# One transformer block with compressed, causal and dilated attention and gated FFN

A Trainium2 kernel in Tile, and a series of changes to it. Each change is traced through the code, then its result is given.

The loop over `units` runs once per weight block: a DMA load, a split into F32R high and low parts on the Scalar, Vector and, for a few units, GPSIMD engines, matmuls into PSUM, and an evacuation. Attention items from `seq` ride on the same loop, one per unit from `FIRST_ITEM` = 9: `qk` at unit i, `sm` and `sm2` at i + 1, `tr` at i + 2, `te` at i + 3, and `pv` for each batch of three items. `Nsa` items hold causal heads, `Dil` items hold three-group dilated heads, and `t` selects the 128-row half of the queries. Scores go to the PSUM tile of tag "s", two banks with one buffer, so each item's first score matmul waits until the previous item's scores have been read. Slots of one tag are reused in code order, and waits between engines follow from the recorded accesses to each tile.

## The inputs

The reference program's inputs, by name, type and shape:

~~~text
x: float32 [1, 256, 1024]
g_mix: float32 [1, 1024]
w_in: float32 [1, 1024, 5656]
pe_cmp_k: float32 [1, 32, 64]
w_cmp_k1: float32 [1, 2048, 128]
w_cmp_k2: float32 [1, 128, 64]
pe_cmp_v: float32 [1, 32, 64]
w_cmp_v1: float32 [1, 2048, 128]
w_cmp_v2: float32 [1, 128, 64]
w_proj_nsa: float32 [1, 512, 1024]
w_proj_dil: float32 [1, 256, 1024]
w_out: float32 [1, 1024, 1024]
g_ffn: float32 [1, 1024]
w_up: float32 [1, 1024, 5632]
conv_w: float32 [1, 3, 2816]
conv_b: float32 [1, 2816]
w_down: float32 [1, 2816, 1024]
g_final: float32 [1024]
~~~

## The kernel

This version passes the check below. Parts that the changes do not touch are left out, as marked.

~~~python
from contextlib import ExitStack
import numpy as np
import concourse.bass as bass
import concourse.bacc as bacc
import concourse.masks as masks
import concourse.tile as tile
from concourse import mybir
from concourse.bass_utils import run_bass_kernel_spmd
F32 = mybir.dt.float32
F32R = mybir.dt.float32r
I32 = mybir.dt.int32
AF = mybir.ActivationFunctionType
OP = mybir.AluOpType
PSUM = bass.MemoryType.PSUM
S = 256
D = 1024
DFF = 2816
NF = DFF // 256
DIN = 5656
LAG = 2
FIRST_ITEM = 9
CHUNKS = (1, 1, 1, 1, 2, 2)
HALF = 1120
SHARED = {25: 1024, 26: 1024}
EPS = 1e-6
BIG = 1e30
UW = 2240
SLOPE_A = [float(s) for s in (2.0 ** (-8.0 * np.arange(1, 9) / 8)).astype(np.float32)]
SLOPE_B = [float(s) for s in (2.0 ** (-8.0 * np.arange(1, 13) / 12)).astype(np.float32)]
DIL = [((g, s), (g, s + 1)) for s in (0, 2) for g in range(3)]
INS = ["x", "g_mix", "w_in", "pe_cmp_k", "w_cmp_k1", "w_cmp_k2", "pe_cmp_v", "w_cmp_v1", "w_cmp_v2",
       "w_proj_nsa", "w_proj_dil", "w_out", "g_ffn", "w_up", "conv_w", "conv_b", "w_down", "g_final"]
def blocks(w):
    def kc(m, *rng):
        m = m.reshape(m.shape[0] // 128, 128, m.shape[1]).transpose(1, 0, 2)
        return np.concatenate([m[:, :, c0:c1] for c0, c1 in rng], axis=2)
    wi, wu, wd = w["w_in"][0], w["w_up"][0], w["w_down"][0]
    b = [kc(wi, (512, 768), (768, 896), (1024, 1152)), kc(wi, (896, 1024), (1152, 1304)), None, None]
    for i in range(2):
        b[2 + i] = kc(wi, *[(h * 64, h * 64 + 64) for h in (2 * i, 2 * i + 4, 2 * i + 1, 2 * i + 5)])
    for c in (1304, 2072):
        cols = [(c + (4 * g + s) * 64, c + (4 * g + s) * 64 + 64) for pair in DIL for g, s in pair]
        b += [kc(wi, *cols[i:i + 4]) for i in (0, 4, 8)]
    b[6:6] = [kc(w["w_cmp_v1"][0], (0, 128))]
    b[5:5] = [kc(w["w_cmp_k1"][0], (0, 128))]
    b += [kc(wi, (c, c + 256)) for c in range(2840, DIN, 256)]
    pn = w["w_proj_nsa"][0].reshape(2, 4, 64, D).transpose(1, 0, 2, 3).reshape(512, D)
    b += [kc(pn, (0, 512)), kc(w["w_proj_dil"][0], (0, D)), kc(pn, (512, 1024))]
    b += [kc(w["w_out"][0], (c, c + 256)) for c in range(0, D, 256)]
    for j in range(NF + LAG):
        if j < NF:
            b += [kc(wu, (c, c + 256)) for c in (j * 256, DFF + j * 256)]
        if j >= LAG:
            b.append(kc(wd[(j - LAG) * 256:(j - LAG + 1) * 256], (0, D)))
    return [m.reshape(128, -1) for m in b]
def small(w):
    def t(v):
        return v.reshape(-1, 128).T
    return np.concatenate([t(w["g_mix"]), t(w["g_ffn"]), t(w["conv_b"]), t(w["conv_w"]), t(w["pe_cmp_k"]),
                           t(w["pe_cmp_v"]), w["w_cmp_k2"][0], w["w_cmp_k2"][0], w["w_cmp_v2"][0]], axis=1)
def first_units(w):
    x = w["x"][0].T.reshape(8, 128, S).transpose(1, 0, 2)
    f = np.concatenate([x, blocks(w)[0].reshape(128, 8, 512)], axis=2)
    g = w["g_mix"].reshape(-1, 128).T
    out = [np.concatenate([f[:, 0, :512], g], axis=1), f[:, 0, 512:]] + [f[:, k] for k in range(1, 8)]
    return np.concatenate([c.reshape(-1) for c in out])
class Unit:
    def __init__(self, n, mm, evac=None, split=None, pre=None, o=0):
        self.n, self.mm, self.evac, self.split, self.pre, self.o = n, mm, evac, split, pre, o
        self.raw = self.hi = self.lo = None
def build(ctx, tc, a, out):
    nc = tc.nc
    V, A, P, T = nc.vector, nc.scalar, nc.gpsimd, nc.tensor
    const = ctx.enter_context(tc.tile_pool(name="const", bufs=1))
    wraw = ctx.enter_context(tc.tile_pool(name="wraw", bufs=3))
    wsp = ctx.enter_context(tc.tile_pool(name="wsp", bufs=3))
    ps = ctx.enter_context(tc.tile_pool(name="ps", bufs=2, space=PSUM))
    ctx.enter_context(tc.manual_schedule())
    def pd(shape, tag="d"):
        return ps.tile([128] + shape, F32, name="ps_" + tag, tag=tag, bufs=1 if tag == "s" else 2)
    xT = const.tile([128, 8, S], F32, name="xT")
    sm_ = const.tile([128, 328], F32, name="small")
    ident = const.tile([128, 128], F32, name="ident")
    masks.make_identity(nc, ident)
    cst = const.tile([128, 4], F32, name="cst")
# ... lines 86 to 90 left out
    def split_tiles(u):
        u.hi = wsp.tile([128, UW], F32R, name="whi", tag="hi")
        u.lo = wsp.tile([128, UW], F32R, name="wlo", tag="lo")
    def split_hi(u, c0=0, c1=None):
        c1 = c1 or u.n
        A.activation(u.hi[:, u.o + c0:u.o + c1], u.raw[:, c0:c1], AF.Copy)
    def split_lo(u, c0=0, c1=None, eng=None):
        c1 = c1 or u.n
        (eng or V).tensor_sub(u.lo[:, u.o + c0:u.o + c1], u.raw[:, c0:c1], u.hi.bitcast(F32)[:, u.o + c0:u.o + c1])
    def split_range(u, c0, c1):
        split_hi(u, c0, c1)
        split_lo(u, c0, c1)
    def hi_of(i):
        if 2 <= i < len(units):
            split_tiles(units[i])
            (units[i].split or (split_hi, split_lo))[0](units[i])
    def lo_of(i):
        if 2 <= i < len(units):
            if i == 27:
                split_lo(units[i], 1024, 2048, P)
                return
            if i in SHARED:
                split_lo(units[i], 0, SHARED[i])
                split_lo(units[i], SHARED[i], 2048, P)
                return
            if i == NFIRST + 1:
                split_lo(units[i], 0, 1024)
                split_lo(units[i], 1024, 2048)
                return
            (units[i].split or (split_hi, split_lo))[1](units[i])
    def load_range(u, c0, c1, q=None):
        (q or nc.sync).dma_start(u.raw[:, c0:c1], bass.AP(tensor=a["wts"].tensor, offset=a["wts"].offset + u.off + c0,
                                                          ap=[[u.n, 128], [1, c1 - c0]]))
    def load_unit(u):
        u.raw = wraw.tile([128, UW], F32, name="raw", tag="raw")
        load_range(u, 0, u.n)
    def parts(groups, w_stationary=True, start=True, stop=True):
        banks = set()
        kick = rt.pop("kick", None)
        if kick:
            (wh, _, xh, _), po = groups[0][2][0], groups[0][1]
            l, r = (wh, xh) if w_stationary else (xh, wh)
            po = pd([64], kick) if len(kick) == 1 else po[:, :64]
            T.matmul(po, l, r[:, :64], start=True, stop=True, skip_group_check=True)
        for (bank, po, ks) in groups:
            for (wh, wl, xh, xl) in ks:
                for x in (xh, xl):
                    l, r = (wh, x) if w_stationary else (x, wh)
                    T.matmul(po, l, r, start=start and bank not in banks, stop=False, skip_group_check=True)
                    banks.add(bank)
        for (bank, po, ks) in groups:
            for n, (wh, wl, xh, xl) in enumerate(ks):
                l, r = (wl, xh) if w_stationary else (xh, wl)
                T.matmul(po, l, r, start=False, stop=stop and n == len(ks) - 1, skip_group_check=True)
    def w3(u, k):
        n = u.n // k
        return (u.hi[:, u.o:u.o + u.n].rearrange("p (k c) -> p k c", k=k),
                u.lo[:, u.o:u.o + u.n].rearrange("p (k c) -> p k c", k=k))
    hTh = const.tile([128, 8, S], F32R, name="hTh")
    hTl = const.tile([128, 8, S], F32R, name="hTl")
    tiny = const.tile([128, 16], F32, name="tiny")
    G2, CB, peT = sm_[:, 8:16], sm_[:, 16:38], sm_[:, 104:136]
    w2k, w2v = sm_[:, 136:264], sm_[:, 264:328]
    def CW(w, t):
        return sm_[:, 38 + 22 * w + t:39 + 22 * w + t]
    def split_x(kt, x, g):
        A.activation(hTh[:, kt], x, AF.Copy, scale=g[:, kt:kt + 1])
        V.scalar_tensor_tensor(hTl[:, kt], x, g[:, kt:kt + 1], hTh.bitcast(F32)[:, kt],
                               op0=OP.mult, op1=OP.subtract)
    def mean_sq(acc, tag):
        p = pd([2], tag)
        for t in range(2):
            T.matmul(p[:, t:t + 1], acc[:, t * 128:(t + 1) * 128], inv_d, start=True, stop=True)
        return p
    def rstd_of(p, name):
        rs = tiny[:, 4:6]
        A.activation(rs, p, AF.Identity, bias=epsc)
        P.tensor_tensor(out=rs, in0=rs, in1=nhalf, op=OP.pow)
        return rs
    def rows_of(rs, name, tag):
        p = pd([S], tag)
        for t in range(2):
            T.matmul(p[:, t * 128:(t + 1) * 128], rs[:, t:t + 1].to_broadcast([128, 128]), ident,
                     start=True, stop=True)
        R = const.tile([128, S], F32, name=name)
        A.activation(R, p, AF.Copy)
        return R
    def bc(R, n):
        return R[:, None, :].to_broadcast([128, n, R.shape[-1]])
    st = ExitStack()
    att = st.enter_context(tc.tile_pool(name="att", bufs=1))
    gates = att.tile([128, 2, 24], F32, name="gates")
    qa = att.tile([128, 4, S], F32, name="qa", tag="qa")
    oah = att.tile([128, 4, S], F32R, name="oah")
    oal = att.tile([128, 4, S], F32R, name="oal")
    KH = att.tile([128, 2, 2, S], F32R, name="KH", tag="KH")
    KL = att.tile([128, 2, 2, S], F32R, name="KL", tag="KL")
    xn = [att.tile([128, D], F32, name="xn", tag=t, bufs=n) for t, n in (("E", 2), ("PT", 3))]
    scB = att.tile([128, 16], F32, name="scB")
    first = [att.tile([128, n * 768 + 8 * (t == "QS")], F32, name="first", tag=t)
             for n, t in zip(CHUNKS, ("QS", "MA", "qb", "MB", "kb", "vb"))]
    M = {}
    def mixer_tiles():
        M["QS"] = att.tile([128, 8, S], F32R, name="QS", tag="QS")
        for n in ("qb", "kb"):
            M[n] = att.tile([128, 6, S], F32, name=n, tag=n)
        M["vb"] = att.tile([128, 2, 3, 256], F32, name="vb", tag="vb")
    Vn = att.tile([128, 2, 280], F32, name="Vn")
    OB = {}
    rt = {}
    def mmT(u, tiles, k, xh, xl, tag="d"):
        p = pd([len(tiles), S], tag)
        wh, wl = w3(u, k)
        parts([(0, p[:, i], [(wh[:, kt, c * 128:c * 128 + 128], wl[:, kt, c * 128:c * 128 + 128], xh[:, kt], xl[:, kt])
                             for kt in range(k)]) for i, c in enumerate(tiles)])
        return p
    def mm_plain(u, tag="d"):
        u.p = mmT(u, [0, 1], 8, hTh, hTl, tag)
    def mm_chunks(chunks, hooks=(), order=(0, 1, 2)):
        def f(u):
# ... lines 211 to 214 left out
            for n in chunks:
                for q, o in enumerate(order):
                    l, r = ((wh, hTh), (wl, hTh), (wh, hTl))[o]
                    for i in range(2):
                        for kt in range(k0, k0 + n):
                            T.matmul(u.p[:, i], l[:, kt, i * 128:i * 128 + 128], r[:, kt],
                                     start=kt == 0 and i == 0 and q == 0, stop=kt == 7 and q == 2,
                                     skip_group_check=True)
                k0 += n
                if k0 in hk:
                    hk[k0]()
        return f
    def mm_nat(u, n):
        wh, wl = w3(u, 8)
        if 2 * n <= 512:
            p = pd([2, n])
            u.p = [p[:, 0], p[:, 1]]
        else:
            p = pd([2, 512], "s")
            u.p = [p[:, 0, :n], p[:, 1, :n]]
        parts([(t if 2 * n > 512 else 0, u.p[t],
                [(wh[:, kt], wl[:, kt], hTh[:, kt, t * 128:t * 128 + 128], hTl[:, kt, t * 128:t * 128 + 128])
                 for kt in range(8)]) for t in range(2)], False)
    xr = {}
    def xc_tile():
        xr["XC"] = att.tile([128, 4, 8, 65], F32R, name="XC", tag="MB")
        V.memset(xr["XC"].bitcast(F32)[:, :, :, 64], 0.0)
    def ev_cmp(u):
        R = rt["R"]
        t = att.tile([128, 2, 2, 128], F32, name="E", tag="E", bufs=2)
        f = att.tile([128, 4, 256], F32, name="PT", tag="PT", bufs=3)
# ... lines 246 to 258 left out
    def split_cmp(i):
        f, XC = xr["f"][:, 2 * i:2 * i + 2].rearrange("p a (c m) -> p a m c", m=8), xr["XC"][:, 2 * i:2 * i + 2]
        A.activation(XC[:, :, :, 0:32], f, AF.Copy)
        V.tensor_sub(XC[:, :, :, 32:64], f, XC.bitcast(F32)[:, :, :, 0:32])
# ... lines 263 to 280 left out
    def ev_k(to, lo, n=2, scale=None):
        def f(u):
            dst = M[to] if isinstance(to, str) else to
            if scale is None:
                V.tensor_tensor(out=dst[:, lo:lo + n], in0=u.p, in1=bc(rt["R"], n), op=OP.mult)
            else:
                V.scalar_tensor_tensor(dst[:, lo:lo + n], u.p, scale, bc(rt["R"], n), op0=OP.mult, op1=OP.mult)
        return f
# ... lines 289 to 299 left out
    def ev_ka(u):
        k = att.tile([128, 2, S], F32, name="E", tag="E", bufs=2)
        V.tensor_tensor(out=k, in0=u.p, in1=bc(rt["R"], 2), op=OP.mult)
        xr["k"] = k
        for g in range(2):
            A.activation(KH[g * 64:g * 64 + 64, g], k[g * 64:g * 64 + 64], AF.Copy)
    def split_keys():
        k = xr["k"]
        for g in range(2):
            h = slice(g * 64, g * 64 + 64)
            A.activation(KH[64 - g * 64:128 - g * 64, g], k[h], AF.Copy)
            V.tensor_sub(KL[h, g], k[h], KH.bitcast(F32)[h, g])
    units.append(Unit(2048, lambda u: None, ev_ka))
    def w1_parts(u, i):
        dst = (u.hi, u.lo)[i]
        r = u.raw[:, i * 1024:i * 1024 + 1024].rearrange("p (m c) -> p m c", m=8)
        return [x[:, :2048].rearrange("p (m h c) -> p m h c", m=8, h=2) for x in (dst, dst.bitcast(F32))] + [r]
    def w1_hi(u):
        for i in range(2):
            d, _, r = w1_parts(u, i)
            A.activation(d[:, :, 0], r, AF.Copy)
    def w1_lo(u):
        for i in range(2):
            d, h, r = w1_parts(u, i)
            V.tensor_sub(d[:, :, 1], r, h[:, :, 0])
# ... lines 325 to 335 left out
    def ev_v(u):
        for t in range(2):
            A.activation(Vn[:, t, :], u.p[t], AF.Copy, scale=rt["rs"][:, t:t + 1])
    def gates_of():
        A.activation(gates, Vn[:, :, 256:280], AF.Exp, scale=-1.0)
        V.tensor_scalar(gates, gates, 1.0, None, op0=OP.add)
        V.reciprocal(gates, gates)
# ... lines 343 to 352 left out
    def ev_qb(lo):
        def f(u):
            for i in range(2):
                V.scalar_tensor_tensor(M["qb"][:, lo + i], u.p[:, i], scB[:, lo + i:lo + i + 1], rt["R"],
                                       op0=OP.mult, op1=OP.mult)
        return f
# ... lines 359 to 366 left out
    def ev_vb(i):
        def f(u):
            for t in range(2):
                A.activation(M["vb"][:, t, i, :], u.p[t], AF.Copy, scale=rt["rs"][:, t:t + 1])
        return f
    for i in range(3):
        units.append(Unit(2048, lambda u: mm_nat(u, 256), ev_vb(i), o=32))
    ML = {}
    def ev_ml(i):
        def f(u):
            ab = i // 4
            if i % 4 == 0:
                ML[ab] = att.tile([128, 8, S], F32, name="ML%d" % ab, tag="MA" if ab == 0 else "MB")
            ev_k(ML[ab], 2 * (i % 4))(u)
        return f
# ... lines 382 to 384 left out
    def mix_out(i, h, hook=None):
        if h == 0:
            mixh.append(att.tile([128, 4, S], F32R, name="mixh", tag="E", bufs=2))
            mixl.append(att.tile([128, 4, S], F32R, name="mixl", tag="PT", bufs=3))
# ... lines 389 to 396 left out
    def mm_pd(u):
        for h in range(4):
            p = mmT(u, [2 * h, 2 * h + 1], 2, OB['h'], OB['l'], "do"[h % 2])
            mB = ML[1][:, 2 * h:2 * h + 2]
            V.tensor_tensor(out=mB, in0=p, in1=mB, op=OP.mult)
            if h % 2:
                mix_out(0, h // 2)
# ... lines 404 to 412 left out
    def between():
        split_lo(units[27], 0, 1024)
        hi_of(28)
# ... lines 416 to 437 left out
    def ev_out(c):
        def f(u):
# ... lines 440 to 443 left out
            if c == 0:
                rt["sqs"] = att.tile([128, 4, 2, S], F32, name="sqs", tag="MA")
# ... lines 446 to 450 left out
            if c == 3:
                rt["acc2"] = const.tile([128, S], F32, name="acc2")
# ... lines 453 to 457 left out
    def ev_u(j):
        def f(u):
            f_ = ffn["pool"]
            U = f_.tile([128, 576], F32, name="U", tag="U", bufs=2)[:, :2 * S + 4].rearrange("p (c s) -> p c s", c=2)
            V.memset(U[:, :, 0:2], 0.0)
            V.tensor_tensor(out=U[:, :, 2:], in0=u.p, in1=bc(rt["R2"], 2), op=OP.mult)
            C = f_.tile([128, 2, S], F32, name="C", tag="C", bufs=2)
# ... lines 465 to 473 left out
    def pre_g(j):
        def f(u):
            C = ffn["C", j]
            A.activation(C, C, AF.Gelu_apprx_tanh)
            V.tensor_tensor(out=C, in0=C, in1=bc(rt["R2"], 2), op=OP.mult)
        return f
    def ev_g(j):
        def f(u):
            f_ = ffn["pool"]
            M = f_.tile([128, 2, S], F32, name="M", tag="M", bufs=2)
            V.tensor_tensor(out=M, in0=u.p, in1=ffn["C", j], op=OP.mult)
            ffn["M", j] = M
        return f
    def post_g(j):
        def f():
            f_ = ffn["pool"]
            M = ffn["M", j]
            h = f_.tile([128, 2, S], F32R, name="ah", tag="ah", bufs=4)
            l = f_.tile([128, 2, S], F32R, name="al", tag="al", bufs=4)
            A.activation(h, M, AF.Copy)
            V.tensor_sub(l, M, h.bitcast(F32))
            ffn["a", j] = (h, l)
        return f
# ... lines 497 to 520 left out
    def norm2():
        rt["rs2"] = rstd_of(mean_sq(rt["acc2"], "o"), "rs2")
# ... lines 523 to 531 left out
    NFIRST = len(units)
# ... lines 533 to 544 left out
    base = att.tile([128, 256], F32, name="base")
    tab = att.tile([128, 5, 256], F32, name="tab")
    def causal(o, i):
        P.affine_select(out=o, in_=i, pattern=[[-1, 256]], compare_op=OP.is_ge, fill=BIG, base=128,
                        channel_multiplier=1)
    def tables_pool1():
        P.iota(base, pattern=[[-1, 256]], base=128, channel_multiplier=1, allow_small_or_imprecise_dtypes=True)
        causal(tab[:, 0], base)
        P.affine_select(out=tab[:, 2], in_=tab[:, 0], pattern=[[1, 256]], compare_op=OP.is_ge, fill=BIG,
                        base=0, channel_multiplier=-1)
    def tables_pool2():
        TC = att.tile([128, 2, 4, 2, 16], F32, name="TC")
        cb = att.tile([128, 2, 16], F32, name="cb")
        P.iota(cb, pattern=[[128, 2], [-16, 16]], base=-31, channel_multiplier=1, allow_small_or_imprecise_dtypes=True)
        bi = att.tile([128, 272], I32, name="bi")
# ... lines 560 to 569 left out
    def tables_dve():
        M01 = att.tile([128, 2, 16], F32, name="M01")
        V.tensor_scalar(M01, tabs["cb"], 0.0, None, op0=OP.is_ge)
        pi = att.tile([128, 512], I32, name="pi")
# ... lines 574 to 581 left out
        mg = att.tile([128, 2], F32, name="mg")
        pj = att.tile([128, 1], I32, name="pj")
# ... lines 584 to 587 left out
    def tables_pool3():
        causal(tab[:, 3], tab[:, 3])
        causal(tab[:, 4], tab[:, 1])
        causal(tab[:, 1], tab[:, 1])
    cmp_ = {}
    def cmp_sum():
        S2 = att.tile([128, 2, 128], F32, name="S2", tag="c1")
# ... lines 595 to 599 left out
    def cmp_fold():
        cmp_["cm"] = pd([512], "o")
        p = cmp_["cm"][:, 0:64].rearrange("p (i c) -> p i c", i=2)
        for i in range(2):
            T.matmul(p[:, i], cmp_["S2"][:, i], tabs["E2"], start=True, stop=True)
    def cmp_gelu():
        w = att.tile([128, 3, 64], F32, name="gl")
# ... lines 607 to 614 left out
        hk = att.tile([128, 32], F32, name="hk")
        hv = att.tile([128, 4, 32], F32, name="hv")
# ... lines 617 to 620 left out
    def cmp_kv():
        p = cmp_["cm"][:, 64:224]
        T.matmul(p[:, 0:32], w2k, cmp_["hk"], start=True, stop=True)
        T.matmul(p[:, 64:128], cmp_["hv"].rearrange("p r c -> p (r c)"), w2v, start=True, stop=True)
        cmp_["pkv"] = p
    def cmp_kv_ev():
        p = cmp_["pkv"]
        kc = cmp_["kc"]
        for g in range(2):
            V.tensor_copy(kc[g * 64:g * 64 + 64, g * 16:g * 16 + 16], p[g * 64:g * 64 + 64, g * 16:g * 16 + 16])
        vc = att.tile([128, 2, 64], F32, name="vc")
        for g in range(2):
            V.tensor_scalar(vc[:, g, :], p[:, 64:128], tabs["mg"][:, g:g + 1], None, op0=OP.mult)
        cmp_["vc"] = vc
    class Cmp:
        def by_keys(self):
            p = cmp_["cm"][:, 256:512]
            for j in range(4):
                T.matmul(p[32 * j:32 * j + 32], cmp_["kc"], qa[:, j], start=True, stop=True, skip_group_check=True)
            self.sT = att.tile([128, S], F32, name="pcT", tag="pcT")
            A.activation(self.sT, p, AF.Copy)
        def qk(self):
            p = cmp_["cm"][:, 256:512]
            for t in range(2):
                T.transpose(p[:, t * 128:t * 128 + 128], self.sT[:, t * 128:t * 128 + 128], ident)
            self.p = p.rearrange("p (t j c) -> p t j c", t=2, j=4)
        def sm(self):
            E = att.tile([128, 2, 8, 16], F32, name="Ec", tag="c1")
            st_ = att.tile([128, 3, 2, 8], F32, name="cst")
            mn, dn, f = st_[:, 0], st_[:, 1], st_[:, 2]
            V.tensor_tensor(out=E, in0=self.p.rearrange("p t j (g c) -> p t (j g) c", g=2),
                            in1=tabs["TC"].rearrange("p t j g c -> p t (j g) c"), op=OP.add)
            V.tensor_reduce(out=mn, in_=E, op=OP.min, axis=mybir.AxisListType.X)
            V.tensor_tensor(out=E, in0=E, in1=mn[:, :, :, None].to_broadcast([128, 2, 8, 16]), op=OP.subtract)
            A.activation(E, E, AF.Exp, scale=-1.0)
            self.E, self.dn, self.f = E, dn, f
# ... lines 657 to 669 left out
        def tr(self):
            p = pd([S], "o")
            for t in range(2):
                T.transpose(p[:, t * 128:(t + 1) * 128], self.E[:, t].rearrange("p h c -> p (h c)"), ident)
            self.pt = p
        def te(self):
            pT = att.tile([128, S], F32, name="pcT", tag="pcT")
            V.tensor_copy(pT, self.pt)
            cmp_["pT"] = pT
        def pv(self):
            pass
        def fin(self):
            pass
    oA, oB = {}, {}
    class Nsa:
        def __init__(self, js, t):
            self.js, self.t, self.nk = js, t, 128 * (t + 1)
            self.n = 4 * len(js)
        def qk(self):
            js, t, nk = self.js, self.t, self.nk
            self.s = pd([2, 512], "s")
            w = 2 * nk
            for c, j in enumerate(js):
                o = [self.s[:, g, c * w:c * w + w].rearrange("p (b k) -> p b k", b=2) for g in range(2)]
                q = [M["QS"][:, g * 4 + j, t * 128:(t + 1) * 128] for g in range(2)]
                for g in range(2):
                    T.matmul(o[g], q[g], KH[:, g, :, :nk], start=c == 0, stop=False, skip_group_check=True)
                for g in range(2):
                    T.matmul(o[g], q[g], KL[:, g, :, :nk], start=False, stop=True, skip_group_check=True)
        def sm(self):
            js, t, nk, n = self.js, self.t, self.nk, self.n
            E = att.tile([128, 1024], F32, name="E", tag="E", bufs=2)
            self.E = E[:, :n * nk].rearrange("p (a k) -> p a k", a=n)
            st_ = att.tile([128, 24], F32, name="ast", tag="ast", bufs=2)
            mn, dn = st_[:, 0:n], st_[:, 8:8 + n]
            for c, j in enumerate(js):
                for g in range(2):
                    for b in range(2):
                        i = 4 * c + 2 * g + b
                        V.tensor_tensor_reduce(out=self.E[:, i],
                                               in0=self.s[:, g, (2 * c + b) * nk:(2 * c + b + 1) * nk],
                                               in1=tab[:, 0, 256 - nk:256], scale=SLOPE_A[g * 4 + j], scalar=3e38,
                                               op0=OP.add, op1=OP.min, accum_out=mn[:, i:i + 1])
            for i in range(n):
                A.activation(self.E[:, i], self.E[:, i], AF.Exp, bias=mn[:, i:i + 1], scale=-1.0,
                             accum_out=dn[:, i:i + 1])
            self.st = st_
        def sm2(self):
# ... lines 718 to 720 left out
            V.reciprocal(dn, dn)
            for c, j in enumerate(js):
                gt = gates[:, t].rearrange("p (g j b) -> p g j b", g=2, j=4)[:, :, j, 1:3]
                V.tensor_tensor(out=f[:, 4 * c:4 * c + 4].rearrange("p (g b) -> p g b", g=2),
# ... lines 725 to 727 left out
        def tr(self):
            self.sl = [(c, k, b, g) for c in range(len(self.js)) for k in range(self.nk // 128)
                       for b in range(2) for g in range(2)]
            self.pt = []
            for q in range(2):
                p = pd([4, 128], "t")
                for i, (c, k, b, g) in enumerate(self.sl[4 * q:4 * q + 4]):
                    T.transpose(p[:, i], self.E[:, 4 * c + 2 * g + b, k * 128:(k + 1) * 128], ident)
                self.pt.append(p)
        def te(self):
            self.PT = att.tile([128, 8, 128], F32, name="PT", tag="PT", bufs=3)
            A.activation(self.PT[:, 0:4], self.pt[0], AF.Copy)
            A.activation(self.PT[:, 4:8], self.pt[1], AF.Copy)
        def pv(self):
            js, t = self.js, self.t
            if t == 1:
                oA[js[0]] = pd([S], "o")
            for i, (c, k, b, g) in enumerate(self.sl):
                T.matmul(oA[js[c]][g * 64:g * 64 + 64, t * 128:(t + 1) * 128],
                         Vn[:, k, b * 128 + g * 64:b * 128 + g * 64 + 64], self.PT[:, i],
                         start=t == 1 and i < 2, stop=False, skip_group_check=True)
            if t == 0:
                for j in js:
                    T.matmul(oA[j], cmp_["vc"][j * 32:j * 32 + 32].rearrange("p g d -> p (g d)"),
                             cmp_["pT"][j * 32:j * 32 + 32, :], start=False, stop=True, skip_group_check=True,
                             tile_position=(j * 32, 0))
        def fin(self):
            if self.t == 0:
                for j in self.js:
                    A.activation(oah[:, j], oA[j], AF.Copy)
                    V.tensor_sub(oal[:, j], oA[j], oah.bitcast(F32)[:, j])
    GRP = [(0, 1, 2), (2, 0, 1)]
    dk = {}
    def dil_tiles():
        d = att.tile([128, 8 * S], F32R, name="DK", tag="QS")
        dk["kh"] = [d[:, c:c + 3 * S].rearrange("p (i k) -> p i k", i=3) for c in (48, 48 + 3 * S)]
        dk["q"] = d[:, 1600:1984].rearrange("p (i k) -> p i k", i=3)
        dk["kl"] = [att.tile([128, 4, S], F32R, name="D" + t, tag=t)[:, :3] for t in ("KH", "KL")]
        for up, kl in enumerate(dk["kl"]):
            P.memset(kl.bitcast(F32)[64 - up * 64:128 - up * 64], 0.0)
    class Dil:
        def __init__(self, ss, t):
            self.ss, self.t, self.nk = ss, t, 128 * (t + 1)
        def split(self):
            if self.t == 0:
                return
            up, i = self.ss[0] % 2, 3 * (self.ss[0] // 2)
            h, o = slice(up * 64, up * 64 + 64), slice(64 - up * 64, 128 - up * 64)
            self.q, self.kh, self.kl = dk["q"], dk["kh"][up], dk["kl"][up]
            q, k = M["qb"][h, i:i + 3, 128:256], M["kb"][h, i:i + 3]
            A.activation(self.q[h], q, AF.Copy)
            A.activation(self.kh[h], k, AF.Copy)
            A.activation(self.kh[o], k, AF.Copy)
            V.tensor_sub(self.q[o], q, self.q.bitcast(F32)[h])
            V.tensor_sub(self.kl[h], k, self.kh.bitcast(F32)[h])
        def qk(self):
            ss, t, nk = self.ss, self.t, self.nk
            pf = pd([2, 512], "s").rearrange("p b c -> p (b c)")
            self.ps = [pf[:, b:b + 3 * nk].rearrange("p (g k) -> p g k", g=3)
                       for b in [(s % 2) * (256 if t else 512) for s in ss]]
            todo = []
            for c, s in enumerate(ss):
                for q, g in enumerate(GRP[s % 2]):
                    i = [(g, s) in pair for pair in DIL].index(True)
                    todo.append((i, DIL[i].index((g, s)), c, q))
            if t == 1:
                seen = set()
                for k in (self.kh, self.kl):
                    for i, up, c, q in sorted(todo):
                        o = self.ps[c][:, q]
                        bank = (ss[0] % 2 + q) // 2
                        T.matmul(o, self.q[:, i % 3], k[:, i % 3], start=bank not in seen, stop=k is self.kl,
                                 skip_group_check=True)
                        seen.add(bank)
                return
            for i, up, c, q in sorted(todo):
                h = up * 64
                T.matmul(self.ps[c][:, q], M["qb"][h:h + 64, i, t * 128:(t + 1) * 128],
                         M["kb"][h:h + 64, i, :nk],
                         start=True, stop=True)
        def sm(self):
            ss, t, nk = self.ss, self.t, self.nk
            E = att.tile([128, 1024], F32, name="E", tag="E", bufs=2)
            self.E = E[:, :3 * len(ss) * nk].rearrange("p (c g k) -> p c g k", c=len(ss), g=3)
            st_ = att.tile([128, 24], F32, name="ast", tag="ast", bufs=2)
            self.dn = st_[:, 8:8 + len(ss)]
            for c, s in enumerate(ss):
                mn = st_[:, c:c + 1]
                V.tensor_tensor_reduce(out=self.E[:, c], in0=self.ps[c], in1=tab[:, 2 - s % 2:5 - s % 2, 256 - nk:256],
                                       scale=SLOPE_B[s], scalar=3e38, op0=OP.add, op1=OP.min, accum_out=mn)
                A.activation(self.E[:, c], self.E[:, c], AF.Exp, bias=mn, scale=-1.0, accum_out=self.dn[:, c:c + 1])
        def sm2(self):
            dn = self.dn
            V.tensor_scalar(dn, dn, 1e-30, None, op0=OP.max)
            V.reciprocal(dn, dn)
            for c in range(len(self.ss)):
                V.tensor_scalar(self.E[:, c], self.E[:, c], dn[:, c:c + 1], None, op0=OP.mult)
        def tr(self):
            self.sl = [(c, k, q) for k in range(self.nk // 128) for q in range(3) for c in range(len(self.ss))]
            self.pt = []
            for i in range(0, 6, 4):
                p = pd([4, 128], "t")
                for n, (c, k, q) in enumerate(self.sl[i:i + 4]):
                    T.transpose(p[:, n], self.E[:, c, q, k * 128:(k + 1) * 128], ident)
                self.pt.append(p)
        def te(self):
            self.PT = att.tile([128, 8, 128], F32, name="PT", tag="PT", bufs=3)
            A.activation(self.PT[:, 0:4], self.pt[0], AF.Copy)
            V.tensor_copy(self.PT[:, 4:6], self.pt[1][:, :2])
        def pv(self):
            ss, t = self.ss, self.t
            mine = {s: [(self.PT[:, i], k, GRP[s % 2][q]) for i, (c, k, q) in enumerate(self.sl) if ss[c] == s]
                    for s in ss}
            if t == 1:
                if ss[0] % 2 == 0:
                    oB["held"] = mine
                    return
                mine = {**oB["held"], **mine}
                oB[ss[0] // 2] = pd([S], "o")
            o = oB[ss[0] // 2]
            n = 3 * (t + 1)
            for i in range(n):
                for s, sl in mine.items():
                    pt, k, g = sl[i]
                    h = slice((s % 2) * 64, (s % 2) * 64 + 64)
                    T.matmul(o[h, t * 128:(t + 1) * 128], M["vb"][:, k, g, s * 64:s * 64 + 64], pt,
                             start=i == 0, stop=i == n - 1, skip_group_check=True)
        def fin(self):
            if self.t == 0:
                j = self.ss[0] // 2
                A.activation(OB['h'][:, j], oB[j], AF.Copy)
                V.tensor_sub(OB['l'][:, j], oB[j], OB['h'].bitcast(F32)[:, j])
    LA = 5
    loaded = 3
    u0, u1 = units[0], units[1]
    def load_to(n):
        nonlocal loaded
        while loaded < min(n, len(units)):
            load_unit(units[loaded])
            loaded += 1
# ... lines 868 to 870 left out
    def load_first(t, c0, n, q=nc.sync):
        nonlocal off
        q.dma_start(t[:, c0:c0 + n], bass.AP(tensor=a["first"].tensor, offset=a["first"].offset + off,
                                             ap=[[n, 128], [1, n]]))
        off += 128 * n
    load_first(first[0], 0, 520)
    load_first(first[0], 520, 256, nc.scalar)
    for n, f in zip(CHUNKS[1:], first[1:]):
        for k in range(n):
            load_first(f, 768 * k, 768)
    u2 = units[2]
    u2.raw = wraw.tile([128, UW], F32, name="raw", tag="raw")
# ... lines 883 to 890 left out
    for n in (512, 256, 128):
        T.matmul(pw[:, :n], epsc.to_broadcast([128, 128]), epsc.to_broadcast([128, n]), start=True, stop=True)
    kc0 = att.tile([128, 32], F32, name="kc0")
    V.memset(kc0, 0.0)
    cmp_["kc"] = kc0
    for g in range(2):
        P.memset(KL.bitcast(F32)[64 - g * 64:128 - g * 64, g], 0.0)
    for i, pair in enumerate(DIL):
        for up, (g, s) in enumerate(pair):
            P.memset(scB[up * 64:up * 64 + 64, i:i + 1], -0.125 / SLOPE_B[s])
    E2 = att.tile([128, 32], F32, name="E2")
    P.memset(E2[64:128], 0.0)
    V.tensor_tensor(out=E2[0:64], in0=ident[0:64, 0:32], in1=ident[0:64, 32:64], op=OP.add)
    tabs["E2"] = E2
    tables_pool1()
    tables_pool2()
    k = 0
    for n, f in zip(CHUNKS, first):
        for c in range(0, 768 * n, 768):
            x, r = f[:, c:c + 256], [f[:, c + 256:c + 512], f[:, c + 512:c + 768]]
# ... lines 911 to 914 left out
            if k < 2:
                V.tensor_copy(h[0], r[0])
            split_x(k, x, first[0][:, 512:520])
            for v in range(2):
                if k > 1 or v:
                    A.activation(h[v], r[v], AF.Copy)
                V.tensor_sub(l[v], r[v], h32[v])
            k += 1
    split_range(u2, 0, HALF)
    ms = tiny[:, 0:2]
    for t in range(2):
        A.activation(xn[t], xn[t], AF.Square, scale=1.0 / 32, accum_out=ms[:, t:t + 1])
    rt["rs"] = tiny[:, 2:4]
    A.activation(ms, ms, AF.Identity, bias=epsc)
    P.tensor_tensor(out=rt["rs"], in0=ms, in1=nhalf, op=OP.pow)
    tables_dve()
    split_range(u2, HALF, 2 * HALF)
    tables_pool3()
    items = {}
    seq = [Nsa(h, t) for q in (0, 2) for h, t in (((q,), 1), ((q + 1,), 1), ((q, q + 1), 0))]
    seq += [Dil(h, t) for q in (0, 2) for h, t in (((q, q + 1), 0), ((q,), 1), ((q + 1,), 1))]
    for n, it in enumerate(seq):
        items.setdefault(FIRST_ITEM + n, []).append(it)
    items[11].append(Cmp())
    batches = {FIRST_ITEM + n + 5: sorted(seq[n:n + 3], key=lambda it: -it.t) for n in range(0, len(seq), 3)}
    def at(i):
        return items.get(i, [])
    post = []
    for i, u in enumerate(units):
        load_to(i + LA)
        if i == 9:
            cmp_sum()
        for it in batches.get(i - 1, []):
            it.fin()
        for it in at(i - 3):
            it.te()
        if i == 11:
            cmp_kv_ev()
        for it in at(i - 1):
            it.sm()
        if i == FIRST_ITEM + 6:
            dil_tiles()
        for it in at(i):
            if isinstance(it, Dil):
                it.split()
        if i > 2:
            lo_of(i + 1)
        if i == 10:
            cmp_gelu()
        for it in at(i - 1):
            it.sm2()
        if i == 14:
            nc.sync.dma_start(xT, a["xT"])
        if i == 3:
            hi_of(5)
            mixer_tiles()
            xc_tile()
            split_cmp(0)
            split_cmp(1)
            u1.evac(u1)
        if i == 4:
            split_keys()
        if i == 14:
            ob = att.tile([128, 4, S], F32R, name="ob", tag="qa")
# ... lines 979 to 982 left out
        if i == NFIRST:
            st.close()
            ffn["pool"] = ctx.enter_context(tc.tile_pool(name="ffn", bufs=1))
            gf = ffn["pool"].tile([128, D], F32, name="gf")
            nc.scalar.dma_start(gf, bass.AP(tensor=a["g_final"].tensor, offset=a["g_final"].offset,
                                            ap=[[0, 128], [1, D]]))
            X = ffn["pool"].tile([128, 2, D], F32, name="X")
            sq = ffn["pool"].tile([128, 512], F32, name="sq")
            Y = ffn["pool"].tile([128, 2, D], F32, name="Y")
# ... lines 992 to 996 left out
        if i == 2:
            split_tiles(units[3])
            for c in (0, 1024):
                split_hi(units[3], c, c + 1024)
        if not 24 <= i <= 26 and i > 1 and i != 3:
            hi_of(i + 2)
        if i == 2:
            u0.evac(u0)
            lo_of(3)
        if i == NFIRST + 1:
# ... lines 1007 to 1013 left out
                                ident)
            for q in range(4):
                A.activation(X[:, q // 2, q % 2 * 512:q % 2 * 512 + 512], pt[q], AF.Copy)
        if post:
            post.pop()()
        if u.pre:
            u.pre(u)
        if u.evac and i not in (0, 1, NFIRST):
            u.evac(u)
        if i in (6, 7):
            q_parts(i - 6)
        if i == 7:
            gates_of()
        if u.pre:
            post.append(post_g(len([q for q in units[:i] if q.pre])))
        first = [it for it in at(i) if isinstance(it, Nsa) or isinstance(it, Dil) and it.t]
        for it in first:
            it.qk()
        if i == 11:
            at(i)[-1].by_keys()
        for it in at(i - 2):
            it.tr()
        for it in at(i):
            if it not in first:
                it.qk()
        for it in batches.get(i, []):
            it.pv()
        if i == 9:
            cmp_fold()
        if i == 10:
            cmp_kv()
    ss3, rs3 = tiny[:, 6:11], tiny[:, 11:13]
    def last(t, ch, c0=0, c1=512):
# ... lines 1047 to 1050 left out
        for j in (NF - 2, NF - 1):
            mm_down_part(downs[j], j, [(t, ch)], c0, c1, y if c0 else None)
        n = {(0, 0): 0, (1, 0): 1, (0, 1): 2, (1, 1): 3}[t, ch] + (c0 > 0)
        ss, r = ss3[:, n:n + 1], rs3[:, t:t + 1]
        V.tensor_tensor(out=xs, in0=xs, in1=y, op=OP.add)
        if c0:
            V.tensor_tensor_reduce(out=sq[:, w:2 * w], in0=xs, in1=xs, scale=1.0 / D, scalar=r,
                                   op0=OP.mult, op1=OP.add, accum_out=ss)
        else:
            A.activation(sq[:, :w], xs, AF.Square, scale=1.0 / 32, accum_out=ss)
            P.tensor_tensor(out=r, in0=r if ch else epsc, in1=ss, op=OP.add)
        if ch and (c0 or t == 0):
            P.tensor_tensor(out=r, in0=ss if c0 else r, in1=nhalf[:, 0:1], op=OP.pow)
        V.tensor_tensor(out=Y[:, t, ch * 512 + c0:ch * 512 + c1], in0=xs, in1=gf[:, ch * 512 + c0:ch * 512 + c1],
                        op=OP.mult)
    def store(t, c):
        o, r = out[0, t * 128:(t + 1) * 128], rs3[:, t:t + 1]
        if c < D:
            V.tensor_scalar(Y[:, t, c:], Y[:, t, c:], r, None, op0=OP.mult)
            nc.sync.dma_start(o[:, c:], Y[:, t, c:])
        A.activation(Y[:, t, :c], Y[:, t, :c], AF.Copy, scale=r)
        (nc.scalar if t else nc.sync).dma_start(o[:, :c], Y[:, t, :c])
    x = X[:, 1, 768:1024]
    V.tensor_tensor(out=x, in0=x, in1=ffn["y"][1][1][:, 256:512], op=OP.add)
    last(0, 0)
    last(1, 0)
# ... lines 1077 to 1081 left out
def kernel(**inputs):
# ... lines 1083 to 1085 left out
    laid = {"xT": np.ascontiguousarray(w["x"][0].T.reshape(8, 128, S).transpose(1, 0, 2)),
            "xn": np.ascontiguousarray(w["x"][0].reshape(2, 128, D).transpose(1, 0, 2)),
            "small": np.ascontiguousarray(small(w)),
            "first": first_units(w),
            "wts": np.concatenate([b.reshape(-1) for b in blocks(w)[1:]]),
            "g_final": np.ascontiguousarray(w["g_final"])}
    for name, v in laid.items():
        arrays[f"in_{name}_dram"] = v
        aps[name] = nc.dram_tensor(f"in_{name}_dram", v.shape, mybir.dt.from_np(v.dtype), kind="ExternalInput").ap()
    out = nc.dram_tensor("out_0_dram", (1, S, D), F32, kind="ExternalOutput").ap()
# ... lines 1096 to 1100 left out
~~~

## The check

Each version is built for the chip and then run in the instruction-level simulator with its race detector on. The run must end, and the outputs must be finite and agree with the reference within bounds. A version can fail by a data race (a PSUM bank conflict among them), a semaphore race, a deadlock, NaN or inf, wrong values, a read of memory that it has not written, or a refusal by the build. The simulator fills memory that was never written with NaN and refuses most reads of bytes that still belong to an earlier tile. Tile gives a tile its slot at its first write; tiles of one tag take their slots in the order in which the code first writes them, while other ready work may be reordered; a deadlock over slots is found when the kernel is built.

## Change 1, to the kernel above

~~~diff
--- before.py
+++ after.py
@@ -183,8 +183,8 @@
     qa = att.tile([128, 4, S], F32, name="qa", tag="qa")
     oah = att.tile([128, 4, S], F32R, name="oah")
     oal = att.tile([128, 4, S], F32R, name="oal")
-    KH = att.tile([128, 2, 2, S], F32R, name="KH", tag="KH")
-    KL = att.tile([128, 2, 2, S], F32R, name="KL", tag="KL")
+    KH = att.tile([128, 2, 2, S], F32R, name="KH")
+    KL = att.tile([128, 2, 2, S], F32R, name="KL")
     xn = [att.tile([128, D], F32, name="xn", tag=t, bufs=n) for t, n in (("E", 2), ("PT", 3))]
     scB = att.tile([128, 16], F32, name="scB")
     first = [att.tile([128, n * 768 + 8 * (t == "QS")], F32, name="first", tag=t)
@@ -757,50 +757,24 @@
                     A.activation(oah[:, j], oA[j], AF.Copy)
                     V.tensor_sub(oal[:, j], oA[j], oah.bitcast(F32)[:, j])
     GRP = [(0, 1, 2), (2, 0, 1)]
-    dk = {}
-    def dil_tiles():
-        d = att.tile([128, 8 * S], F32R, name="DK", tag="QS")
-        dk["kh"] = [d[:, c:c + 3 * S].rearrange("p (i k) -> p i k", i=3) for c in (48, 48 + 3 * S)]
-        dk["q"] = d[:, 1600:1984].rearrange("p (i k) -> p i k", i=3)
-        dk["kl"] = [att.tile([128, 4, S], F32R, name="D" + t, tag=t)[:, :3] for t in ("KH", "KL")]
-        for up, kl in enumerate(dk["kl"]):
-            P.memset(kl.bitcast(F32)[64 - up * 64:128 - up * 64], 0.0)
     class Dil:
         def __init__(self, ss, t):
             self.ss, self.t, self.nk = ss, t, 128 * (t + 1)
-        def split(self):
-            if self.t == 0:
-                return
-            up, i = self.ss[0] % 2, 3 * (self.ss[0] // 2)
-            h, o = slice(up * 64, up * 64 + 64), slice(64 - up * 64, 128 - up * 64)
-            self.q, self.kh, self.kl = dk["q"], dk["kh"][up], dk["kl"][up]
-            q, k = M["qb"][h, i:i + 3, 128:256], M["kb"][h, i:i + 3]
-            A.activation(self.q[h], q, AF.Copy)
-            A.activation(self.kh[h], k, AF.Copy)
-            A.activation(self.kh[o], k, AF.Copy)
-            V.tensor_sub(self.q[o], q, self.q.bitcast(F32)[h])
-            V.tensor_sub(self.kl[h], k, self.kh.bitcast(F32)[h])
         def qk(self):
             ss, t, nk = self.ss, self.t, self.nk
             pf = pd([2, 512], "s").rearrange("p b c -> p (b c)")
-            self.ps = [pf[:, b:b + 3 * nk].rearrange("p (g k) -> p g k", g=3)
-                       for b in [(s % 2) * (256 if t else 512) for s in ss]]
+            self.ps = [pf[:, 256 * (s % 2):256 * (s % 2) + 768].rearrange("p (g k) -> p g k", g=3)
+                       [:, :, 256 - nk if s % 2 else 0:256 if s % 2 else nk] for s in ss]
             todo = []
             for c, s in enumerate(ss):
                 for q, g in enumerate(GRP[s % 2]):
                     i = [(g, s) in pair for pair in DIL].index(True)
                     todo.append((i, DIL[i].index((g, s)), c, q))
-            if t == 1:
-                seen = set()
-                for k in (self.kh, self.kl):
-                    for i, up, c, q in sorted(todo):
-                        o = self.ps[c][:, q]
-                        bank = (ss[0] % 2 + q) // 2
-                        T.matmul(o, self.q[:, i % 3], k[:, i % 3], start=bank not in seen, stop=k is self.kl,
-                                 skip_group_check=True)
-                        seen.add(bank)
-                return
-            for i, up, c, q in sorted(todo):
+            if t == 0:
+                todo.sort()
+            else:
+                todo = [todo[q] for q in ((1, 0, 2) if ss[0] % 2 else (0, 2, 1))]
+            for i, up, c, q in todo:
                 h = up * 64
                 T.matmul(self.ps[c][:, q], M["qb"][h:h + 64, i, t * 128:(t + 1) * 128],
                          M["kb"][h:h + 64, i, :nk],
@@ -931,12 +905,11 @@
     split_range(u2, HALF, 2 * HALF)
     tables_pool3()
     items = {}
-    seq = [Nsa(h, t) for q in (0, 2) for h, t in (((q,), 1), ((q + 1,), 1), ((q, q + 1), 0))]
-    seq += [Dil(h, t) for q in (0, 2) for h, t in (((q, q + 1), 0), ((q,), 1), ((q + 1,), 1))]
+    seq = [c(h, t) for c in (Nsa, Dil) for q in (0, 2) for h, t in (((q,), 1), ((q + 1,), 1), ((q, q + 1), 0))]
     for n, it in enumerate(seq):
         items.setdefault(FIRST_ITEM + n, []).append(it)
     items[11].append(Cmp())
-    batches = {FIRST_ITEM + n + 5: sorted(seq[n:n + 3], key=lambda it: -it.t) for n in range(0, len(seq), 3)}
+    batches = {FIRST_ITEM + n + 5: seq[n:n + 3] for n in range(0, len(seq), 3)}
     def at(i):
         return items.get(i, [])
     post = []
@@ -952,11 +925,6 @@
             cmp_kv_ev()
         for it in at(i - 1):
             it.sm()
-        if i == FIRST_ITEM + 6:
-            dil_tiles()
-        for it in at(i):
-            if isinstance(it, Dil):
-                it.split()
         if i > 2:
             lo_of(i + 1)
         if i == 10:
@@ -1026,7 +994,7 @@
             gates_of()
         if u.pre:
             post.append(post_g(len([q for q in units[:i] if q.pre])))
-        first = [it for it in at(i) if isinstance(it, Nsa) or isinstance(it, Dil) and it.t]
+        first = [it for it in at(i) if isinstance(it, Nsa)]
         for it in first:
             it.qk()
         if i == 11:
~~~

The change drops the hi/lo operands of `Dil` (`dil_tiles`, `split`), uses plain fp32 products for `t == 1`, interleaves two heads' scores in the "s" tile, and moves `t == 0` items last with unsorted `batches`. Two things are to be checked: whether `t == 0` matmuls on partition halves 0 and 64 never write one PSUM bank together, and whether `pv` creates each `oB` tile before `t == 0` uses it.

For `t == 0`, `nk` is 128 and the views step by 256 columns. Even heads start at columns 0, 256 and 512; odd heads take the upper 128 of each step and start at 384, 640 and 896. A bank holds 512 fp32 columns. `DIL` still pairs `(g, s)` with `(g, s + 1)`, so even heads lie on half 0 and odd heads on half 64.

After `todo.sort()` the item `Dil((0, 1), 0)` writes columns 0, 640, 256, 896, 512, 384. The fourth matmul, from half 64, writes 896 in the second bank; the fifth, from half 0, writes 512 there, with no wait between. The Trainium skill ("PSUM — Partial Sum Buffer") states that different row tiles cannot access one bank at the same time and that software must order them. These two collide; the sixth would repeat it in the first bank.

Each slice of `seq` has `t` = 1, 1, 0, so `oB[ss[0] // 2] = pd([S], "o")` precedes the `t == 0` use. That place holds, but its `pv` runs at unit 20, after the colliding `qk` at unit 17.

Verdict: it fails with a data race.

Result: the version failed with a data race.

~~~text
PsumBankConflict: PSUM bank conflict (core 0): PE WRITE(ps_s_1616) and the earlier PE WRITE(ps_s_1616) both use PSUM bank 5, partitions 0-31, and nothing orders them: the earlier instruction is PE instruction #939 and engine PE is only synchronized with PE instructions through #881. PSUM collision: two Tensor Engine matmuls from different row tiles (stationary operands at SBUF partitions 64 and 0, tiling mode 64x128) write the same PSUM bank quadrant (partitions 0-127 and 0-127) without ordering. The PE array runs different row tiles of one tiling mode concurrently; on trn2 this is NRT error 1004 (PSUM_COLLISION) at 4 or more fp32 columns per matmul and silently wrong sums at 1-2 columns. Order the two with a semaphore wait, or put them on different banks. (neuron-cc's scheduler fences such pairs, in a pass concourse does not run; Tile serializes the accesses to each PSUM bank.)
[cut]
~~~

## Change 2, to the kernel above

~~~diff
--- before.py
+++ after.py
@@ -790,17 +790,11 @@
                 for q, g in enumerate(GRP[s % 2]):
                     i = [(g, s) in pair for pair in DIL].index(True)
                     todo.append((i, DIL[i].index((g, s)), c, q))
-            if t == 1:
-                seen = set()
-                for k in (self.kh, self.kl):
-                    for i, up, c, q in sorted(todo):
-                        o = self.ps[c][:, q]
-                        bank = (ss[0] % 2 + q) // 2
-                        T.matmul(o, self.q[:, i % 3], k[:, i % 3], start=bank not in seen, stop=k is self.kl,
-                                 skip_group_check=True)
-                        seen.add(bank)
-                return
-            for i, up, c, q in sorted(todo):
+            if t == 0:
+                todo.sort()
+            else:
+                todo = [todo[q] for q in ((1, 0, 2) if ss[0] % 2 else (0, 2, 1))]
+            for i, up, c, q in todo:
                 h = up * 64
                 T.matmul(self.ps[c][:, q], M["qb"][h:h + 64, i, t * 128:(t + 1) * 128],
                          M["kb"][h:h + 64, i, :nk],
~~~

The change replaces the `t == 1` products of `Dil.qk` over `self.q`, `self.kh` and `self.kl` with one fp32 matmul per head from `M["qb"]` and `M["kb"]`, leaving `split` in place. Two things are to be checked: whether a `start=True` matmul leaves intact the finished scores of another head in its bank, and whether the `dk` tiles, written but no longer read by a matmul, still get and release their slots.

For `t == 1` an item holds one head index `s`, and with `DIL` pairing `(g, s)` with `(g, s + 1)` all three entries have `up` equal to `s % 2`. The even order `(0, 2, 1)` writes columns 0, 512, 256; the odd order `(1, 0, 2)` writes 512, 256, 768. The third matmul in each case shares a bank with an earlier one. `start=True` clears the bank's written bits and leaves its data. Every score is a single matmul with `start=True, stop=True`, and none accumulates later, so the earlier scores stay intact for `sm`. One partition half per item also means that no two row tiles meet.

`dil_tiles` at unit 15 first writes the new "KH" and "KL" tiles with memsets, and `split` at unit 16 first writes the new "QS" tile. The last `Nsa` reads of those slots are emitted at unit 14, so the slots come free. `split` itself reads back `self.q` and `self.kh` on rows `h`, which the Scalar engine has just written. A release waits for the accesses that exist, writes included; a missing matmul read holds nothing, and the tiles end with `st.close()`.

Verdict: it passes the check.

Result: the version passed the check.

## Change 3, to the kernel above

~~~diff
--- before.py
+++ after.py
@@ -783,8 +783,8 @@
         def qk(self):
             ss, t, nk = self.ss, self.t, self.nk
             pf = pd([2, 512], "s").rearrange("p b c -> p (b c)")
-            self.ps = [pf[:, b:b + 3 * nk].rearrange("p (g k) -> p g k", g=3)
-                       for b in [(s % 2) * (256 if t else 512) for s in ss]]
+            self.ps = [pf[:, 256 * (s % 2):256 * (s % 2) + 768].rearrange("p (g k) -> p g k", g=3)
+                       [:, :, 256 - nk if s % 2 else 0:256 if s % 2 else nk] for s in ss]
             todo = []
             for c, s in enumerate(ss):
                 for q, g in enumerate(GRP[s % 2]):
~~~

The change gives `self.ps` in `Dil.qk` a new layout, in which even and odd heads of a `t == 0` item interleave in 128-column pieces across both banks of the "s" tile. Two things are to be checked: whether the `t == 1` views still match the `bank` expression that sets `start`, and whether `t == 0` matmuls on partition halves 0 and 64 never write one bank together.

For `t == 1`, `nk` is 256, so both slices become 0:256 and the view is the 768 columns from `256 * (s % 2)`. Even heads get columns 0, 256, 512 and odd heads 256, 512, 768. In banks of 512 that is 0, 0, 1 and 0, 1, 1, which is what `bank = (ss[0] % 2 + q) // 2` yields. This place holds.

For `t == 0`, `nk` is 128. Even heads start at 0, 256 and 512, odd heads at 384, 640 and 896. `DIL` puts even heads on half 0 and odd heads on half 64. `sorted(todo)` in the first `Dil` item, at unit 15, yields columns 0, 640, 256, 896, 512, 384, with halves 0 and 64 alternating. The fourth matmul writes 896 from half 64 and the fifth writes 512 from half 0, both in the second bank, with no wait between them. The Trainium skill ("PSUM — Partial Sum Buffer") states that row tiles of one tiling mode must not write one bank and quadrant together. Each output spans all 128 partitions, so the pair races; column 384 against 0 and 256 would follow in the first bank.

Verdict: it fails with a data race.

Result: the version failed with a data race.

~~~text
PsumBankConflict: PSUM bank conflict (core 0): PE WRITE(ps_s_1462) and the earlier PE WRITE(ps_s_1462) both use PSUM bank 5, partitions 0-31, and nothing orders them: the earlier instruction is PE instruction #823 and engine PE is only synchronized with PE instructions through #763. PSUM collision: two Tensor Engine matmuls from different row tiles (stationary operands at SBUF partitions 64 and 0, tiling mode 64x128) write the same PSUM bank quadrant (partitions 0-127 and 0-127) without ordering. The PE array runs different row tiles of one tiling mode concurrently; on trn2 this is NRT error 1004 (PSUM_COLLISION) at 4 or more fp32 columns per matmul and silently wrong sums at 1-2 columns. Order the two with a semaphore wait, or put them on different banks. (neuron-cc's scheduler fences such pairs, in a pass concourse does not run; Tile serializes the accesses to each PSUM bank.)
[cut]
~~~

## Change 4, on top of change 2

~~~diff
--- before.py
+++ after.py
@@ -27,7 +27,7 @@
 UW = 2240
 SLOPE_A = [float(s) for s in (2.0 ** (-8.0 * np.arange(1, 9) / 8)).astype(np.float32)]
 SLOPE_B = [float(s) for s in (2.0 ** (-8.0 * np.arange(1, 13) / 12)).astype(np.float32)]
-DIL = [((g, s), (g, s + 1)) for s in (0, 2) for g in range(3)]
+DIL = [((0, 0), (2, 0)), ((1, 0), (0, 1)), ((2, 1), (1, 1)), ((0, 2), (2, 2)), ((1, 2), (0, 3)), ((2, 3), (1, 3))]
 INS = ["x", "g_mix", "w_in", "pe_cmp_k", "w_cmp_k1", "w_cmp_k2", "pe_cmp_v", "w_cmp_v1", "w_cmp_v2",
        "w_proj_nsa", "w_proj_dil", "w_out", "g_ffn", "w_up", "conv_w", "conv_b", "w_down", "g_final"]
 def blocks(w):
@@ -183,8 +183,8 @@
     qa = att.tile([128, 4, S], F32, name="qa", tag="qa")
     oah = att.tile([128, 4, S], F32R, name="oah")
     oal = att.tile([128, 4, S], F32R, name="oal")
-    KH = att.tile([128, 2, 2, S], F32R, name="KH", tag="KH")
-    KL = att.tile([128, 2, 2, S], F32R, name="KL", tag="KL")
+    KH = att.tile([128, 2, 2, S], F32R, name="KH")
+    KL = att.tile([128, 2, 2, S], F32R, name="KL")
     xn = [att.tile([128, D], F32, name="xn", tag=t, bufs=n) for t, n in (("E", 2), ("PT", 3))]
     scB = att.tile([128, 16], F32, name="scB")
     first = [att.tile([128, n * 768 + 8 * (t == "QS")], F32, name="first", tag=t)
@@ -757,34 +757,14 @@
                     A.activation(oah[:, j], oA[j], AF.Copy)
                     V.tensor_sub(oal[:, j], oA[j], oah.bitcast(F32)[:, j])
     GRP = [(0, 1, 2), (2, 0, 1)]
-    dk = {}
-    def dil_tiles():
-        d = att.tile([128, 8 * S], F32R, name="DK", tag="QS")
-        dk["kh"] = [d[:, c:c + 3 * S].rearrange("p (i k) -> p i k", i=3) for c in (48, 48 + 3 * S)]
-        dk["q"] = d[:, 1600:1984].rearrange("p (i k) -> p i k", i=3)
-        dk["kl"] = [att.tile([128, 4, S], F32R, name="D" + t, tag=t)[:, :3] for t in ("KH", "KL")]
-        for up, kl in enumerate(dk["kl"]):
-            P.memset(kl.bitcast(F32)[64 - up * 64:128 - up * 64], 0.0)
     class Dil:
         def __init__(self, ss, t):
             self.ss, self.t, self.nk = ss, t, 128 * (t + 1)
-        def split(self):
-            if self.t == 0:
-                return
-            up, i = self.ss[0] % 2, 3 * (self.ss[0] // 2)
-            h, o = slice(up * 64, up * 64 + 64), slice(64 - up * 64, 128 - up * 64)
-            self.q, self.kh, self.kl = dk["q"], dk["kh"][up], dk["kl"][up]
-            q, k = M["qb"][h, i:i + 3, 128:256], M["kb"][h, i:i + 3]
-            A.activation(self.q[h], q, AF.Copy)
-            A.activation(self.kh[h], k, AF.Copy)
-            A.activation(self.kh[o], k, AF.Copy)
-            V.tensor_sub(self.q[o], q, self.q.bitcast(F32)[h])
-            V.tensor_sub(self.kl[h], k, self.kh.bitcast(F32)[h])
         def qk(self):
             ss, t, nk = self.ss, self.t, self.nk
             pf = pd([2, 512], "s").rearrange("p b c -> p (b c)")
-            self.ps = [pf[:, b:b + 3 * nk].rearrange("p (g k) -> p g k", g=3)
-                       for b in [(s % 2) * (256 if t else 512) for s in ss]]
+            self.ps = [pf[:, 256 * (s % 2):256 * (s % 2) + 768].rearrange("p (g k) -> p g k", g=3)
+                       [:, :, 256 - nk if s % 2 else 0:256 if s % 2 else nk] for s in ss]
             todo = []
             for c, s in enumerate(ss):
                 for q, g in enumerate(GRP[s % 2]):
@@ -925,8 +905,7 @@
     split_range(u2, HALF, 2 * HALF)
     tables_pool3()
     items = {}
-    seq = [Nsa(h, t) for q in (0, 2) for h, t in (((q,), 1), ((q + 1,), 1), ((q, q + 1), 0))]
-    seq += [Dil(h, t) for q in (0, 2) for h, t in (((q, q + 1), 0), ((q,), 1), ((q + 1,), 1))]
+    seq = [c(h, t) for c in (Nsa, Dil) for q in (0, 2) for h, t in (((q,), 1), ((q + 1,), 1), ((q, q + 1), 0))]
     for n, it in enumerate(seq):
         items.setdefault(FIRST_ITEM + n, []).append(it)
     items[11].append(Cmp())
@@ -946,11 +925,6 @@
             cmp_kv_ev()
         for it in at(i - 1):
             it.sm()
-        if i == FIRST_ITEM + 6:
-            dil_tiles()
-        for it in at(i):
-            if isinstance(it, Dil):
-                it.split()
         if i > 2:
             lo_of(i + 1)
         if i == 10:
@@ -1020,7 +994,7 @@
             gates_of()
         if u.pre:
             post.append(post_g(len([q for q in units[:i] if q.pre])))
-        first = [it for it in at(i) if isinstance(it, Nsa) or isinstance(it, Dil) and it.t]
+        first = [it for it in at(i) if isinstance(it, Nsa)]
         for it in first:
             it.qk()
         if i == 11:
~~~

The change re-pairs the heads in `DIL`, removes `dil_tiles` and `split`, interleaves the score views in `self.ps`, and puts `t == 1` items before `t == 0` in each `Dil` group. Two things are to be checked: whether `blocks`, `scB` and `qk` place every head in the same pair and half, and whether matmuls on partition halves 0 and 64 keep to different PSUM banks.

`DIL` names twelve heads, each once, so `index(True)` finds one pair for each. `blocks` cuts the query and key columns by `for pair in DIL for g, s in pair`, 64 columns per head, putting a pair's first member ahead of its second. `scB` enumerates the same list with `up * 64`, and `qk` derives `i` and `h = up * 64` from it. All three places agree. `qk` reads only `M["qb"]` and `M["kb"]`, so nothing needs the removed tiles.

For heads 0 and 1, half 0 holds (0, 0), (1, 0) and (2, 1); half 64 holds (2, 0), (0, 1) and (1, 1). With `GRP` and the `t == 0` views, half 0 writes columns 0, 256, 384 and half 64 writes 512, 640, 896. For `t == 1` the even head writes 0 and 256 from half 0 and 512 from half 64; the odd head writes 256 from half 0 and 512 and 768 from half 64. Half 0 thus stays below column 512, the bank boundary, and half 64 above it. Heads 2 and 3 repeat the pattern three pairs later, so the row tiles never share a bank.

Verdict: it passes the check.

Result: the version passed the check.

## Change 5, to the kernel above

~~~diff
--- before.py
+++ after.py
@@ -27,7 +27,7 @@
 UW = 2240
 SLOPE_A = [float(s) for s in (2.0 ** (-8.0 * np.arange(1, 9) / 8)).astype(np.float32)]
 SLOPE_B = [float(s) for s in (2.0 ** (-8.0 * np.arange(1, 13) / 12)).astype(np.float32)]
-DIL = [((g, s), (g, s + 1)) for s in (0, 2) for g in range(3)]
+DIL = [((0, 0), (2, 0)), ((1, 0), (0, 1)), ((2, 1), (1, 1)), ((0, 2), (2, 2)), ((1, 2), (0, 3)), ((2, 3), (1, 3))]
 INS = ["x", "g_mix", "w_in", "pe_cmp_k", "w_cmp_k1", "w_cmp_k2", "pe_cmp_v", "w_cmp_v1", "w_cmp_v2",
        "w_proj_nsa", "w_proj_dil", "w_out", "g_ffn", "w_up", "conv_w", "conv_b", "w_down", "g_final"]
 def blocks(w):
~~~

The change replaces the head pairs in `DIL`, so that some pairs hold two groups of one head index or mix two head indices, and leaves everything else as it was. Two things are to be checked: whether the half and pair range that `split` copies hold every head that `Dil.qk` looks up, and whether `t == 0` matmuls on partition halves 0 and 64 write different PSUM banks.

`split` takes `up` as `self.ss[0] % 2` and copies that half of pairs `i:i + 3`. For head 0 this is half 0 of pairs 0 to 2, which now holds (0, 0), (1, 0) and (2, 1). `qk` looks up (2, 0) at pair 0, half 64, yet multiplies `self.q[:, i % 3]`, which carries (0, 0). This place is a fault of wrong scores, but it needs a `t == 1` item, and the first of those is at unit 16.

Unit 15 holds `Dil((0, 1), 0)`. Its views start at column 0 for the even head and 512 for the odd one, one bank each, with steps of 128. `sorted(todo)` begins with (0, 0), on half 0 at column 0, then (2, 0), on half 64 at column 256. Both lie in the first bank across all 128 partitions, and no wait separates the two matmuls. The Trainium skill ("PSUM — Partial Sum Buffer") states that different row tiles may not write one bank and quadrant together and that software must order them. The race is met here, one unit before the wrong scores.

Verdict: it fails with a data race.

Result: the version failed with a data race.

~~~text
PsumBankConflict: PSUM bank conflict (core 0): PE WRITE(ps_s_1462) and the earlier PE WRITE(ps_s_1462) both use PSUM bank 4, partitions 0-31, and nothing orders them: the earlier instruction is PE instruction #820 and engine PE is only synchronized with PE instructions through #763. PSUM collision: two Tensor Engine matmuls from different row tiles (stationary operands at SBUF partitions 0 and 64, tiling mode 64x128) write the same PSUM bank quadrant (partitions 0-127 and 0-127) without ordering. The PE array runs different row tiles of one tiling mode concurrently; on trn2 this is NRT error 1004 (PSUM_COLLISION) at 4 or more fp32 columns per matmul and silently wrong sums at 1-2 columns. Order the two with a semaphore wait, or put them on different banks. (neuron-cc's scheduler fences such pairs, in a pass concourse does not run; Tile serializes the accesses to each PSUM bank.)
[cut]
~~~
